# A change to a kernel

A Trainium2 kernel in Tile. Each change is traced through the code before it is run; then its result is given, and at the end why.

## The inputs

From the reference program:

~~~python
D_MODEL = 1024
BATCH = 1
SEQ = 512
DEPTH = 2
HEAD_DIM = 64
N_HEADS_A = 8
N_HEADS_B = 8
N_KV_HEADS_B = 2
DILATED_BRANCHES = ((128, 1), (512, 4), (2048, 16))
WINDOW_B = 128
REL_BUCKETS = 32
REL_MAX_DIST = 1024
N_REL_HEADS = N_HEADS_A + N_HEADS_B
D_ATTN_IN = (3 * N_HEADS_A + N_HEADS_B + 2 * N_KV_HEADS_B) * HEAD_DIM
D_ATTN_OUT = (N_HEADS_A + N_HEADS_B) * HEAD_DIM
RWKV_HEAD = 64
RWKV_HEADS = D_MODEL // RWKV_HEAD
DECAY_LORA = 64
AAA_LORA = 64
GATE_LORA = 128
D_FF = 4 * D_MODEL
N_ATTN_LAYERS = (DEPTH + 1) // 2
N_RWKV_LAYERS = DEPTH // 2
NORM_EPS = 1e-6
GN_EPS = 64e-5
NEG_INF = -1e30
F32 = jnp.float32
DEPTH_2 = 1
PLE_DIM = 256
S5_WIDTH = 512
S5_GROUP = 16
S5_GROUPS = S5_WIDTH // S5_GROUP
S5_STATE = 64
S5_DT_MIN = 1e-3
S5_DT_MAX = 1e-1
LRU_WIDTH = 1280
LRU_HEADS = 10
LRU_HEAD_DIM = LRU_WIDTH // LRU_HEADS
LRU_C = 8.0
CONV_WIDTH = 4
IN_COLS = 2 * S5_WIDTH + 2 * LRU_WIDTH + 2 * D_MODEL
_drawn_inputs = setup_inputs
def setup_inputs(seed=0):
    out = dict(first_inputs(seed))
    for name, value in second_inputs(seed + 1).items():
        if name != "x":
            out[name + "_2"] = value
    return out
def setup_inputs(seed=0):
    import zlib
    import numpy as np
    out = dict(_drawn_inputs(seed))
    spreads = {}
    factors = {'attn_sink': 8.0,
     'rk_gn_b': 4.613,
     'rk_w1': 5.709,
     'rk_w2': 6.013,
     's5_a_re_2': 64.0,
     's5_a_im_2': 37.576,
     's5_log_dt_2': 45.056,
     's5_b_re_2': 52.864,
     's5_b_im_2': 54.632,
     's5_c_re_2': 52.768,
     's5_c_im_2': 51.952,
     'conv_b_2': 5.697,
     'lru_b_a_2': 44.761,
     'lru_b_x_2': 8.0,
     'g_post_2': 2.849}
    for name, (base, spread) in spreads.items():
        noise = np.random.default_rng([zlib.crc32(name.encode()), seed]).standard_normal(out[name].shape)
        drawn = base * np.exp(spread * noise) if base else spread * noise
        out[name] = __import__('jax').numpy.asarray(drawn.astype(out[name].dtype))
    for name, factor in factors.items():
        out[name] = (out[name] * factor).astype(out[name].dtype)
    return out
~~~

## The kernel

This version passes the check below. Parts that the changes do not touch are left out, as marked.

~~~python
import math
from contextlib import ExitStack
import numpy as np
import concourse.bass as bass
import concourse.tile as tile
from concourse import mybir
from concourse._compat import with_exitstack
from concourse.masks import make_identity
F32 = mybir.dt.float32
F32R = mybir.dt.float32r
AF = mybir.ActivationFunctionType
ALU = mybir.AluOpType
AX = mybir.AxisListType
PSUM = bass.MemoryType.PSUM
S = 512
D = 1024
NT = 4
KD = 8
class Net:
# ... lines 20 to 29 left out
    def weave(self, streams, slow=1.0):
        nc = self.nc
        seen = len(nc.cur_bb.bb.instructions)
        free, ready, last, used, cols, table = {}, {}, {}, [128], {}, [AF.Exp]
# ... lines 34 to 96 left out
        engine = lambda x: "PE" if callable(x[3]) else x[3] if isinstance(x[3], str) else x[3][0]
# ... lines 98 to 110 left out
    def pool(self, ctx, name, bufs=1, **k):
        return ctx.enter_context(self.tc.tile_pool(name=name, bufs=bufs, reuse_waits="tile", **k))
# ... lines 113 to 144 left out
    def rstd(self, x, n=D, eps=1e-6):
        nc = self.nc
        sq = self.nrm.tile([128, n], mybir.dt.bfloat16, name="sq", tag="sq", bufs=1)
        ss = self.nrm.tile([128, 1], F32, name="ss", tag="ss")
# ... lines 149 to 159 left out
        for half in range(2):
# ... lines 161 to 171 left out
        def tile(i):
            u = self.nrm.tile([128, D], F32, name="u", tag="u")
            r = self.rstd(h[i])
            self.nc.vector.scalar_tensor_tensor(out=u, in0=h[i], scalar=r, in1=gb, op0=ALU.mult, op1=ALU.mult)
            self.transpose_split(u, i, hi, lo)
# ... lines 177 to 276 left out
    def attention(self, h, g_pre, w_in, sink, w_out, rel_table, onehot, biasc, scratch, g_post):
# ... lines 278 to 280 left out
        with ExitStack() as c:
# ... lines 282 to 309 left out
            qs, ks, vs, tts, acc, oT, held = {}, {}, {}, {}, {}, {}, dict(w=0, mm=0, s=0, pt=0, close=0)
# ... lines 311 to 342 left out
                    t = tts[c, e] = sp.tile([128, 896], F32, name="tt", tag="tt", bufs=3)
                    nc.sync.dma_start(out=t[:, :n], in_=bass.AP(scratch.tensor, (2 * c + e) * 1024 + 384 - lo, [[1, 128], [1, n]]))
            def heads_q(c, p):
                t = at.tile([128, 2, S], F32R, name="qs", tag="qs", bufs=3)
                half = [slice(0, 64), slice(64, 128)]
# ... lines 348 to 356 left out
            def heads_k(p):
                t = at.tile([128, 2, 2, S], F32R, name="ks", tag="ks", bufs=3)
                half = [slice(0, 64), slice(64, 128)]
# ... lines 360 to 457 left out
            def unit(s):
                for m in range(s, 32, UNITS):
# ... lines 460 to 479 left out
                    for e in range(2):
                        yield DV, ps[e], tts[c, e]
                        if e == 0:
                            pr2 = (self.nrm.tile([128, D], F32, name="u", tag="u") if s else
                                   sp.tile([128, D], F32, name="pr", tag="pr", bufs=1))
                        pr = pr2[:, e * 512:(e + 1) * 512]
                        V.tensor_tensor_reduce(out=pr[:, :n], in0=ps[e][:, :n], in1=tts[c, e][:, o:o + n], scale=-1.0,
# ... lines 487 to 491 left out
                    for e in range(2):
                        yield AC, prs[e]
                        A.activation(out=prs[e][:, :n], in_=prs[e][:, :n], func=AF.Exp, scale=-1.0, bias=mn[:, i, e:e + 1],
# ... lines 495 to 518 left out
            def close():
                for c in range(8):
                    yield lambda: done[c] == 4
                    mn, den, pv = acc[c]
                    if c > 3:
                        es = small.tile([128, NT, 2], F32, name="es", tag="es", bufs=2)
                        yield DV, mn
                        V.tensor_tensor(out=es, in0=mn, in1=sk[:, 2 * c - 8:2 * c - 6].unsqueeze(1).to_broadcast([128, NT, 2]),
# ... lines 527 to 536 left out
                    V.tensor_copy(out=rb, in_=den.unsqueeze(3).to_broadcast([128, NT, 2, 64]))
# ... lines 538 to 550 left out
                    t = oT[c] = at.tile([128, 2, S], F32R, name=f"oT{c}", tag="qs", bufs=3) if c == 7 else \
                        sp.tile([128, 2, S], F32R, name=f"oT{c}", tag="va" if c > 4 else f"oT{c}", bufs=2 if c > 4 else 1)
# ... lines 553 to 556 left out
            outs = [at.tile([128, 2, D], F32, name="ao", tag="ks", bufs=3) for _ in range(2)]
# ... lines 558 to 594 left out
    def sincos_small(self, pool, th, n, tag):
# ... lines 596 to 621 left out
        sn, cs = t("sn"), t("cs")
        v.scalar_tensor_tensor(out=sn, in0=s, scalar=2.0, in1=c, op0=ALU.mult, op1=ALU.mult)
        v.scalar_tensor_tensor(out=cs, in0=s, scalar=-2.0, in1=s, op0=ALU.mult, op1=ALU.mult)
        v.tensor_scalar(out=cs, in0=cs, scalar1=1.0, scalar2=None, op0=ALU.add)
        return cs, sn
# ... lines 627 to 647 left out
    def s5_prep(self, keep, a_re, a_im, log_dt, b_re, b_im, c_re, c_im, s5_d, conv_w, conv_b, b_a, b_x, lam, ks_d, es_d, cs_d):
        nc, tc = self.nc, self.tc
        V, G = nc.vector, nc.gpsimd
        TT = lambda e, o, a, b, op: e.tensor_tensor(out=o, in0=a, in1=b, op=op)
        STT = lambda e, o, a, s, b, o0, o1: e.scalar_tensor_tensor(out=o, in0=a, scalar=s, in1=b, op0=o0, op1=o1)
        TS = lambda e, o, a, s1, s2, o0, o1: e.tensor_scalar(out=o, in0=a, scalar1=s1, scalar2=s2, op0=o0, op1=o1)
        M, AD, SU = ALU.mult, ALU.add, ALU.subtract
        k = {}
        with tc.tile_pool(name="s5e", bufs=1) as s5e:
# ... lines 657 to 696 left out
            V.tensor_copy(out=raw3[:, 2, :].rearrange("p (b n) -> p b n", b=2), in_=ld.unsqueeze(2).to_broadcast([16, 2, 64]))
# ... lines 698 to 701 left out
            for j, t in enumerate((lre, lim, ldt)):
# ... lines 703 to 709 left out
            cs, sn = self.sincos_small(s5e, th, 16, "q")
# ... lines 711 to 713 left out
            TT(V, pwr[:, :, 1], rho, cs, M)
            TT(V, pwi[:, :, 1], rho, sn, M)
# ... lines 716 to 737 left out
            pr = [(cs, sn)]
# ... lines 739 to 747 left out
            for j in range(4):
# ... lines 749 to 752 left out
                for lv in range(6):
                    m = 1 << lv
                    wr, wi = (t[:, ps4].unsqueeze(2).to_broadcast([128, 4, m]) for t in (pr[3 + lv][0], nwi[lv]))
                    self.cmul(G, s5e, er[:, :, m:2 * m], ei[:, :, m:2 * m], er[:, :, 0:m], ei[:, :, 0:m], wr, wi, [4, m], "et")
                for n, t in enumerate((er, ei)):
# ... lines 758 to 765 left out
            self.cmul(V, s5e, bbr, bbi, bb[0], bb[1], zr.unsqueeze(2).to_broadcast([128, 16, 16]),
                      zi.unsqueeze(2).to_broadcast([128, 16, 16]), [16, 16], "cm", tags=("tA", "tB"))
# ... lines 768 to 779 left out
            for j in range(4):
                for hp in range(2):
                    pr_ = slice(4 * j + 2 * hp, 4 * j + 2 * hp + 2)
                    b = lambda t, ax, m: t.unsqueeze(ax).to_broadcast([128, 2, m, 16])
# ... lines 784 to 789 left out
                    for n, t in enumerate((wr, wi)):
# ... lines 791 to 795 left out
                        nc.sync.dma_start(out=cs_d[j, :, n, 0, 256 * hp:256 * hp + 256], in_=wT)
                        nc.sync.dma_start(out=cs_d[j, :, n, 1, 288 * hp:288 * hp + 288], in_=t.rearrange("p a b c -> p (a b c)"))
                    for hf in range(2):
                        kp = self.pt.tile([16, 2, 128], F32, name="ptr", tag="ptr")
                        for g in range(2):
                            for n, (b_, w_) in enumerate(((bbr, wr), (bbi, wi))):
                                r0 = slice(64 * hf, 64 * hf + 64)
                                nc.tensor.matmul(kp[:, g, :], lhsT=b_[r0, 4 * j + 2 * hp + g, :],
                                                 rhs=w_[r0, g, 0:8].rearrange("p a b -> p (a b)"), start=(n == 0), stop=(n == 1))
                        V.tensor_copy(out=kt[:, :, 128:256], in_=kp)
                        nc.sync.dma_start(out=ks_d[8 * j + 4 * hp:8 * j + 4 * hp + 4].rearrange("(a b) c x -> b c a x", b=2)[hf], in_=kt)
        return k
    def block2(self, h_src, kp, p, g_pre, w_in, w_glu, w_bs, w_a, w_x, w_bl, w_out, g_post, w_ple, w_gate,
               us_d, ks_d, ys_d, es_d, cs_d, h, before, out):
        nc, tc = self.nc, self.tc
        V, G, A = nc.vector, nc.gpsimd, nc.scalar
        TT = lambda e, o, a, b, op: e.tensor_tensor(out=o, in0=a, in1=b, op=op)
# ... lines 813 to 815 left out
        M, AD, SU = ALU.mult, ALU.add, ALU.subtract
        PE, AC, DV, PO = "PE", "Activation", "DVE", "Pool"
# ... lines 818 to 832 left out
        with ExitStack() as c0:
            yp = self.pool(c0, "yp")
            col, hb, nsp4 = kp["col"], kp["hb"], kp["nsp4"]
            half = lambda nm, t=F32: yp.tile([128, S], t, name=nm, tag=nm)
            xs = [half(f"ys0{j}") for j in range(4)]
            yl, ys = {}, {}
            sl = [yp.tile([128, S], F32, name=f"sl{k}") for k in range(4)]
            with ExitStack() as c2:
# ... lines 841 to 864 left out
                def project():
                    ps = [self.bank() for _ in range(4)]
                    halves = [self.products(ps[j], wt[j], u, 2) for j in range(4)]
                    for j, x in enumerate(halves + halves):
                        yield PE, *wt[j % 4], *u
                        next(x)
                    for n, (kind, k) in enumerate(order):
                        if n < 4:
                            pm = ps[n]
                            yield AC, pm
                        else:
                            yield lambda: n in wt and (kind != "x" or k < RING or (kind, k - RING) in did)
                            wh, wl = wt[n]
                            pm = self.bank()
                            yield PE, wh, wl, pm
                            for kk in range(KD):
                                self.mm3(pm, (wh[:, kk, :], wl[:, kk, :]), (u[0][:, kk, :], u[1][:, kk, :]), kk == 0, kk == KD - 1)
                                if kk % 4 == 3:
                                    yield (PE,) if kk == 3 else (AC, pm)
                        cnt["w"] += 1
                        if kind == "s":
                            ACT(xs[k], pm, AF.Copy)
                            yield DV, pm
                            xp = s5.tile([128, 8, 64], F32, name="xp", tag="tC")
                            V.tensor_copy(out=xp, in_=pm.rearrange("p (q t) -> p t q", t=8))
                            nc.sync.dma_start(out=us_d[k * 128:(k + 1) * 128, :], in_=xp.rearrange("p t q -> p (t q)"))
                        elif kind == "x":
                            t = lp.tile([128, 3 + S], F32, name="xt", tag="xt", bufs=RING)
                            G.memset(t[:, 0:3], 0.0)
                            ACT(t[:, 3:], pm, AF.Copy)
                        else:
                            t = sl[k] if kind == "h" else half(f"yl0{k}")
                            ACT(t, pm, AF.Tanh, scale=0.5)
                            yield DV, t
                            STT(V, t, t, 1.0, pm, AD, M)
                        got[kind, k] = None if kind == "s" else t
                def s5_core():
                    f2 = lambda t: t.rearrange("p a q -> p (a q)")
                    nxt = {}
                    def load(nm, j, *sh):
                        if j == 4:
                            return
                        t = nxt[nm] = s5.tile([128] + list(sh), F32, name=nm, tag=nm)
# ... lines 908 to 917 left out
                    for nm, *sh in (WT, EE, TZ, WO):
                        load(nm, 0, *sh)
                    yield lambda: ("s", 3) in got
                    for j in range(4):
# ... lines 922 to 944 left out
                        V.tensor_copy(out=rt, in_=kp["rho8"][:, ps4].unsqueeze(2).to_broadcast([128, 4, 64]))
# ... lines 946 to 996 left out
                        ys[j] = [half(f"ys{n}{j}", F32R) for n in range(2)]
                        ACT(ys[j][0], yj, AF.Copy, scale=0.5)
                        yield DV, ys[j][0]
                        STT(V, ys[j][1], yj, 0.5, ys[j][0].bitcast(F32), M, SU)
                ths = {}
                def lru(s):
                    T = lambda nm, w=S: lp.tile([128, w], F32, name=nm, tag=f"{nm}{s}")
                    for k in range(s, 10, 2):
# ... lines 1005 to 1026 left out
                        th_, ti, w_ = th2[:, s, :], T("ti"), half(f"yl1{k}")
                        ACT(th_, pa, AF.Tanh, scale=0.5, bias=hb[:, k:k + 1])
                        yield AC, th_
                        ACT(w_, th_, AF.Exp, scale=nsp4[:, k:k + 1], bias=nsp4[:, k:k + 1])
                        yield AC, th_
                        ACT(th_, th_, AF.Tanh, scale=nsp4[:, k:k + 1], bias=nsp4[:, k:k + 1])
                        yield AC, px
                        ACT(ti, px, AF.Tanh, scale=0.5, bias=hb[:, 10 + k:11 + k])
# ... lines 1035 to 1041 left out
                        if ("sq", k ^ 1) in did:
                            yield AC, th2
                            ACT(th2, th2, AF.Sqrt, scale=-0.25)
# ... lines 1045 to 1054 left out
                        yl[k] = [half(f"yl{n}{k}", F32R) for n in range(2)]
# ... lines 1056 to 1059 left out
            with ExitStack() as c2:
# ... lines 1061 to 1063 left out
                def mmk(pm, w, src, ks, first, last):
                    for n, k in enumerate(ks):
                        self.mm3(pm, (w[0][:, n, :], w[1][:, n, :]), src[k],
                                 first and n == 0, last and n == len(ks) - 1)
                kc = lambda w, c, n: w[0:n * 128, c * 128:(c + 1) * 128].rearrange("(k p) c -> p k c", p=128)
                for k in range(4):
                    wh, wl = self.chunk(kc(w_glu, 4 + k, 4), kc(w_glu, k, 4))
                    pb = self.bank()
                    mmk(pb, (wh, wl), ys, range(4), True, True)
                    tb = gp.tile([128, S], F32, name="tb", tag="tb")
                    ACT(tb, pb, AF.Tanh, scale=0.5)
                    STT(V, tb, tb, 1.0, sl[k], AD, M)
                    pa = self.bank()
                    mmk(pa, (wh[:, 4:8], wl[:, 4:8]), ys, range(4), True, True)
                    TT(V, tb, pa, tb, M)
                    ACT(yg[k][0], tb, AF.Copy, scale=0.25)
                    STT(V, yg[k][1], tb, 0.25, yg[k][0].bitcast(F32), M, SU)
                for k in range(8):
# ... lines 1082 to 1084 left out
                    for n in range(2):
                        def ev(pm, n=n):
                            t_[n] = gp.tile([128, S], F32, name=f"tg{n}", tag=f"tg{n}")
                            ACT(t_[n], pm, AF.Tanh, scale=0.5)
# ... lines 1089 to 1099 left out
                for k in range(8):
                    ACT(mh[:, k, :], mg[k], AF.Copy, scale=0.5)
                    STT(V, ml[:, k, :], mg[k], 0.5, mh[:, k, :].bitcast(F32), M, SU)
            with ExitStack() as c3:
# ... lines 1104 to 1107 left out
                for ch in range(2):
                    ws = [self.chunk(w_out[j * 256:(j + 1) * 256, ch * 512:(ch + 1) * 512].rearrange("(k p) c -> p k c", p=128))
                          for j in range(4)]
                    for i in range(NT):
                        pm = self.bank()
                        t = slice(i * 128, (i + 1) * 128)
                        for k in range(8):
                            wh, wl = ws[k // 2]
                            self.mm3(pm, (mh[:, k, t], ml[:, k, t]), (wh[:, k % 2, :], wl[:, k % 2, :]), k == 0, k == 7)
                        V.tensor_copy(out=outs[i][:, ch * 512:(ch + 1) * 512], in_=pm)
# ... lines 1118 to 1136 left out
                for ch in range(2):
# ... lines 1138 to 1140 left out
                    for i in range(NT):
                        t = slice(i * 128, (i + 1) * 128)
                        pm = self.bank()
                        for k in range(8):
                            wh, wl = ws[k // 2]
                            self.mm3(pm, (xh[:, k, t], xl[:, k, t]), (wh[:, k % 2, :], wl[:, k % 2, :]), k == 0, k == 7)
# ... lines 1147 to 1150 left out
                        ACT(t_, pm, AF.Tanh, scale=0.5)
# ... lines 1152 to 1159 left out
    def rwkv(self, g_pre, mu_p, mu_n, w_r, w_k, w_v, w_o, k_k, k_a, r_k, gn_w, gn_b, w0, w1, w2, a0, a1, a2,
             g1, g2, g_post, rkv_d, y_d, nd_d, xd_d, masks, h, h_d, before, after):
        nc, tc = self.nc, self.tc
        V, G = nc.vector, nc.gpsimd
        TT = lambda e, o, a, b, op: e.tensor_tensor(out=o, in0=a, in1=b, op=op)
# ... lines 1165 to 1167 left out
        MM = lambda o, l, r, a, b: nc.tensor.matmul(o, lhsT=l, rhs=r, start=a, stop=b)
        M, AD, SU, BY = ALU.mult, ALU.add, ALU.subtract, ALU.bypass
# ... lines 1170 to 1174 left out
        def tile(i):
            nc.sync.dma_start(out=h_d[i * 128:(i + 1) * 128, :], in_=h[i])
            ui = self.nrm.tile([128, D], F32, name="u", tag="u")
            rs = self.rstd(h[i])
            STT(V, ui, h[i], rs, g_in, M, M)
            for half in range(2):
                p = self.pt.tile([128, 4, 128], F32, name="ptr", tag="ptr")
                for q in range(4):
                    k = half * 4 + q
                    nc.tensor.transpose(p[:, q, :], ui[:, k * 128:(k + 1) * 128], self.ident)
                uo = u[:, half * 4:half * 4 + 4, 1 + i * 128:1 + (i + 1) * 128]
                if half:
                    V.tensor_copy(out=uo, in_=p)
                else:
                    ACT(uo, p, AF.Copy)
        yield tile
        with ExitStack() as c0:
            prm = self.pool(c0, "rprm", side="right")
            with ExitStack() as c1:
# ... lines 1194 to 1196 left out
                for n, lst in enumerate(((("mp", mu_p, 48), ("mn", mu_n, 48)),
# ... lines 1198 to 1227 left out
            for hp in range(2):
                hs = slice(64 * hp, 64 * hp + 64)
# ... lines 1230 to 1232 left out
            with ExitStack() as c1:
                mxp, tmp = self.pool(c1, "mxp", 12), self.pool(c1, "mtmp", 3)
                def mix(c):
                    res = []
                    for k in range(KD):
                        m = mxp.tile([128, 2, S], F32R, name="mx", tag="mx")
                        t = tmp.tile([128, S], F32, name="mt", tag="mt")
                        ACT(t, u[:, k, 1:S + 1], AF.Copy, scale=c0v[:, c * 8 + k:c * 8 + k + 1])
# ... lines 1241 to 1251 left out
                def lora1(w, mx, func, dst, scale=1.0, post=False):
                    wt = self.chunk2(w) if w.shape[-1] == 64 else None
                    def ev(p):
                        ACT(dst, p, func, scale=scale)
# ... lines 1256 to 1266 left out
                for j, (w, c, f) in enumerate(((w1, 1, AF.Tanh), (a1, 4, AF.Copy))):
                    t = tmp.tile([128, S], F32, name="lt", tag="lt", bufs=2)
                    th = tmp.tile([128, S], F32R, name="lth", tag="lth", bufs=2)
                    lora1(w, mix(c), f, t)
                    ACT(th, t, AF.Copy)
                    for d in range(2):
                        hs = slice(64 * d, 64 * d + 64)
                        V.tensor_copy(out=lhl[0:64, d, j], in_=th[hs])
                        TT(V, lhl[64:128, d, j], t[hs], th[hs].bitcast(F32), SU)
                big(w_v, 2, mix(3))
                big(w_r, 0, mix(0))
                xg = mix(5)
                for d in range(2):
                    lora1(g1[d], xg, AF.Tanh, lg[d], 0.5, True)
            before.close()
            with ExitStack() as c1:
# ... lines 1283 to 1301 stand in the diff
                TQ = lambda: T2("tmq", 3)[:, :S]
                H = lambda i: slice(64 * i, 64 * i + 64)
                Q = lambda i: slice(32 * i, 32 * i + 32)
                c64 = lambda t: t[:, :S].rearrange("p (c t) -> p c t", t=64)
                c65 = lambda t: t.rearrange("p (c t) -> p c t", t=65)
                flat = lambda t: t.rearrange("p a b -> p (a b)")
                chunk_of = lambda n: (n, 7 - n)
                rows = lambda p: slice(p * 128, (p + 1) * 128)
                PE, AC, DV, PO = "PE", "Activation", "DVE", "Pool"
                sts = [{} for _ in range(8)]
                done = dict(merge=0, lora=0, tail=0, early=0, bk=0, pre=0, inverse=0, mid=0, post=0, step=0)
                done["side", 0] = done["side", 1] = 0
                selr = sh.tile([128, 16], F32, name="selr")
                for p in range(8):
                    TS(V, selr[:, 2 * p:2 * p + 2], sel2, col("rk", p), None, M, BY)
                def head_bcast(r, t):
                    yield AC, r
                    ACT(t.rearrange("p (a b) -> p a b", b=64), r.unsqueeze(2).to_broadcast([128, 8, 64]), AF.Copy)
# ... lines 1320 to 1324 left out
                def front(p, st):
                    yield lambda: done["lora"] >= 4 * p
                    w = ld.tile([128, 2, 2, 128], F32, name="w", tag="w")
                    for e in range(2):
                        nc.sync.dma_start(out=w[H(e), :, 0, :], in_=w2[:, :, rows(p)].rearrange("d l c -> l d c"))
                        nc.sync.dma_start(out=w[H(e), :, 1, :], in_=a2[:, :, rows(p)].rearrange("d l c -> l d c"))
# ... lines 1331 to 1337 left out
                    k, r = (ld.tile([128, S], F32, name=n, tag=n, bufs=1) for n in "kr")
# ... lines 1339 to 1343 left out
                    ACT(kk, k, AF.Copy, scale=col("kk", p))
# ... lines 1345 to 1348 left out
                    for i in range(16):
                        MM(b[Q(i % 4), i // 4 * 2:i // 4 * 2 + 2], t[:, i * 32:i * 32 + 32], sel2, True, True)
                    yield DV, b
                    rn = stp.tile([128, 8], F32, name="rn", tag="rn")
                    TS(V, rn, b[:, 0:8], 1e-24, None, ALU.max, BY)
                    yield PO, rn
                    TT(G, rn, rn, self.mhalf.to_broadcast([128, 8]), ALU.pow)
# ... lines 1356 to 1359 left out
                def half(p, st, d):
                    yield lambda: "w" in st
                    wh, wl = st["w"]
                    l, P, ta, kd = (T2(f"{n}{d}", 1) for n in "lPtk")
                    l3, ta, kd = c65(l)[:, :, 1:65], ta[:, :S], kd[:, :S]
                    def lora(j):
                        b = bank()
                        MM(b, wh[:, d, j], lhl[:, d, j], True, False)
                        MM(b, wl[:, d, j], lhl[:, d, j], False, True)
                        done["lora"] += 1
                        return b
                    def tanh(j, o, b):
                        ACT(o, b, AF.Tanh, scale=0.5, bias=hwa[:, j * 16 + d * 8 + p:j * 16 + d * 8 + p + 1])
# ... lines 1373 to 1375 left out
                    G.memset(c65(l)[:, :, 0:1], 0.0)
                    yield AC, b
                    tanh(0, l3, c64(b))
# ... lines 1379 to 1383 left out
                    tanh(1, ta, b)
                    yield DV, l
                    V.tensor_tensor_scan(out=P, data0=cm, data1=l, initial=0.0, op0=M, op1=AD)
                    yield AC, ta
                    ACT(kd, ta, AF.Identity, scale=hka[:, p:p + 1], bias=omk[:, p:p + 1])
                    yield AC, ta
                    ACT(ta, ta, AF.Identity, scale=self.mhalf, bias=self.mhalf)
                    ez, ex = l, P
                    yield AC, P
                    ACT(ez, P, AF.Exp, scale=-KAP if d else KAP)
                    yield AC, P
                    ACT(ex, P, AF.Exp, scale=KAP if d else -KAP)
                    yield lambda: "kk" in st
                    k, r, kk = st["k"], st["r"], st["kk"]
                    yield PO, kd, k
                    TT(G, kd, kd, k, M)
                    yield PO, ta, kk
                    TT(G, ta, ta, kk, M)
# ... lines 1402 to 1408 stand in the diff
                        bk = st["bk", d, h] = arp.tile([128, 4, 2, 64], F32, name=f"bk{d}{h}", tag=f"bk{d}{h}", bufs=1)
                        c = slice(4 * (h ^ d), 4 * (h ^ d) + 4)
                        be = c65(ex)[:, c, d:d + 64]
                        af = c65(ex)[:, c, 1 - d:65 - d]
                        e3 = c65(ez)[:, c, 1 - d:65 - d]
                        yield PO, kd, ez
                        TT(G, bk[:, :, 1 - d, :], c64(kd)[:, c], e3, M)
                        yield DV, kk, ex
                        TT(V, A[:, c, d, :], c64(kk)[:, c], be, M)
                        yield DV, ta, ez
                        TT(V, bk[:, :, d, :], c64(ta)[:, c], e3, M)
                        yield PO, ex, r
# ... lines 1421 to 1428 stand in the diff
                    yield PE, kd
                    b = bank()
                    for i in range(16):
                        MM(b[Q(i % 4), i // 4 * 2:i // 4 * 2 + 2], kd[:, i * 32:i * 32 + 32], selr[:, 2 * p:2 * p + 2], True, True)
                    yield DV, b
                    V.tensor_copy(out=st["bns"][:, d], in_=b[:, 0:8])
                    st["bonus", d] = True
                def scores(p, st):
                    nt_ = T2("nt", 1)[:, :S].rearrange("p (a b) -> p a b", b=32)
                    for i in range(4):
                        yield lambda: min(done["side", 0], done["side", 1]) > 2 * p + i // 2 and done["step"] >= 2 * (4 * p + i - 9) + 2
                        bk, ar = ([st[x] for x in y] for y in ((("bk", 0, i // 2), ("bk", 1, i // 2)), (("ar", 0), ("ar", 1))))
                        bks = lambda d, c: flat(bk[d][:, c % 4])
                        at = qp.tile([128, 2, 2, 3, 128], F32, name="at", tag="at")
                        for hp in range(2):
                            yield PE, *bk, *ar
                            b = bank().rearrange("p (j x) -> p j x", j=2)
                            for j in range(2):
                                for d in range(2):
                                    c = chunk_of(2 * i + j)[d]
                                    MM(b[:, j, 128 * d:128 * d + 128], bks(d, c)[H(hp)], flat(ar[d][H(hp), c]), True, True)
                            yield DV, b
                            TT(V, at[:, :, hp, 0::2, :], b.rearrange("p j (d x) -> p j d x", d=2), mk.unsqueeze(1).to_broadcast([128, 2, 2, 128]), M)
# ... lines 1452 to 1464 left out
                        for j in range(2):
                            for d in range(2):
                                nc.tensor.transpose(b[:, j, d, :], bks(d, chunk_of(2 * i + j)[d]), self.ident)
# ... lines 1468 to 1472 left out
                def inverse(p, st):
                    yield lambda: done["pre"] > p
                    N = sh.tile([128, 32, 32], F32, name="N", tag="N")
                    X = sh.tile([128, 16, 32], F32, name="X", tag="X")
                    for e in range(2):
                        nc.sync.dma_start(out=N[H(e)].rearrange("p a b -> p (a b)"), in_=nd_d[p])
                        nc.sync.dma_start(out=X[H(e)], in_=nd_d[p].rearrange("x (i e t) -> x i e t", e=2, t=32)[:, :, e, :])
                    yield DV, N, X
                    xt = sh.tile([128, 240], F32, name="xt_", tag="xt_")
                    for j in range(1, 31):
                        m, n = (j + 1) // 2, 31 - j
                        t = xt[:, :m * n].rearrange("p (i c) -> p i c", c=n)
                        TT(V, t, X[:, 0:m, j].unsqueeze(2).to_broadcast([128, m, n]),
                           N[:, j, j + 1:32].unsqueeze(1).to_broadcast([128, m, n]), M)
# ... lines 1487 to 1489 left out
                    for e in range(2):
                        V.memset(flat(X[H(e)])[:, e:512:34], 1.0)
                        nc.sync.dma_start(out=xd_d[p].rearrange("x (i e t) -> x i e t", e=2, t=32)[:, :, e, :], in_=X[H(e)])
                    done["inverse"] += 1
                def early(p, st):
# ... lines 1495 to 1498 left out
                    uv = [uvp.tile([128, 8, 2, 64], F32, name=f"uv{d}", tag=f"uv{d}") for d in range(2)]
                    st["uv"] = uv
                    for d in range(2):
                        yield PO,
                        G.memset(uv[d][H(d)], 0.0)
                    yield PE, v
                    b = bank().rearrange("p (c t) -> p c t", t=128)
                    for c in range(4):
                        MM(b[:, c, :], v[:, 128 * c:128 * c + 128], cmat, True, True)
                    for e in range(2):
                        yield AC, b
                        ACT(uv[0][64:128].rearrange("p (c e) h v -> p c e (h v)", e=2)[:, :, e], b[H(e)], AF.Copy)
                    nc.sync.dma_start(out=uv[1][0:64], in_=uv[0][64:128])
                    done["early"] += 1
                def merge(p, st):
                    yield lambda: done["inverse"] > p and done["early"] > p
                    yz = sh.tile([128, 32, 32], F32, name="yz", tag="yz")
                    yb, zb = yz[:, 0:16], yz[:, 16:32]
                    t3 = tts[p % 2].rearrange("p c h t -> p (c h) t")
# ... lines 1518 to 1523 left out
                    V.transpose(out=zb, in_=yb)
                    for q in range(2):
                        nc.sync.dma_start(out=t3[Q(2 + q), :, 32 * q:32 + 32 * q], in_=zb[Q(2 + q)])
                    for q in range(2):
                        yield AC, yz
                        ACT(yb[Q(2 * q)], zb[Q(2 * q)], AF.Copy)
                    mx, rsb = yb, zb
                    b = bank().rearrange("p (x t) -> p x t", t=32)
                    for i in range(4):
                        if i % 2 == 0:
                            yield PE, st["at", i], mx
                        for x in range(4 * i, 4 * i + 4):
                            for d in range(2):
                                o = 32 + 32 * d
                                MM(b[Q((1, 2)[d] if x % 2 else 3 * d), x, :], st["at", i][Q(3 * d), x // 2 % 2, x % 2, 2 * d, o:o + 32], mx[Q(3 * d), x, :], True, True)
                    for d in range(2):
                        for hp in range(2):
                            yield AC, b
                            ACT(rsb[Q(1 + d), hp::2], b[Q(1 + d if hp else 3 * d), hp::2], AF.Copy)
                    b = bank().rearrange("p (x t) -> p x t", t=32)
                    for x in range(16):
                        if x % 8 == 0:
                            yield PE, rsb, mx
                        for d in range(2):
                            MM(b[Q(1 + d if x % 2 else 3 * d), x, :], rsb[Q(1 + d), x, :], mx[Q(1 + d), x, :], True, True)
                    for d in range(2):
                        for hp in range(2):
                            yield AC, b
                            ACT(t3[Q(3 * d), hp::2, 32 - 32 * d:64 - 32 * d], b[Q(1 + d if hp else 3 * d), hp::2], AF.Copy)
                    st["merged"] = True
                    done["merge"] += 1
                def lhs(at, d, hp):
                    return flat(at[:, hp])[:, 64 + 128 * d:192 + 128 * d]
                def mid(p, st):
                    yield lambda: "merged" in st
                    ar, uv, tt = [st["ar", d] for d in range(2)], st["uv"], tts[p % 2]
                    def ahead(i):
                        b = bank().rearrange("p (j h e x) -> p j h e x", j=2, h=2, e=2)
                        at = st["q", i]
                        for j in range(2):
                            cs = chunk_of(2 * i + j)
                            for d in range(2):
                                MM(b[H(d), j, :, 0, :], ar[d][:, cs[d], d, :], self.ident.rearrange("p (h x) -> p h x", h=2), True, True)
                            for hp in range(2):
                                for d in range(2):
                                    MM(b[H(d), j, hp, 1, :], at[:, j, hp, 2 * d, H(d)], uv[d][:, cs[d], hp, :], True, True)
                        return b
                    for i in range(4):
                        yield lambda: ("q", min(i + 1, 3)) in st and done["step"] >= 2 * (4 * p + i - 3) + 2
                        at = st["q", i]
                        if i == 0:
                            yield PE, at, *uv
# ... lines 1576 to 1579 left out
                        if i < 3:
                            yield PE, st["q", i + 1]
                            nx = ahead(i + 1)
                        yield PE, ax, tt
                        b = bank().rearrange("p (j h x) -> p j h x", j=2, h=2)
                        for j in range(2):
                            for hp in range(2):
                                for d in range(2):
                                    MM(b[H(d), j, hp, :], tt[H(d), 2 * i + j, hp, :], ax[H(d), 2 * j + hp], True, True)
                        yield AC, b
                        ta = tas[i % 2]
                        for d in range(2):
                            ACT(ta[H(d), d], b[H(d), :, :, 0:64], AF.Copy)
                        yield AC, b
                        ACT(uv[0][H(0), 2 * i:2 * i + 2], b[H(0), :, :, 64:128], AF.Copy)
                        yield AC, b
                        ACT(uv[1][H(1), 6 - 2 * i:8 - 2 * i][:, ::-1], b[H(1), :, :, 64:128], AF.Copy)
                        yield PE, ta
                        b = bank().rearrange("p (j d x) -> p j d x", j=2, d=2)
                        for j in range(2):
                            for d in range(2):
                                for hp in range(2):
                                    MM(b[H(hp), j, d, :], ta[:, d, j, hp, :], lhs(at[:, j], d, hp), True, True)
                        yield DV, b
                        m = mp.tile([128, 2, 2, 128], F32, name="m", tag="m", bufs=3)
                        for d in range(2):
                            cs = slice(6 - 2 * i, 8 - 2 * i) if d else slice(2 * i, 2 * i + 2)
                            r = ar[d][:, cs, 1 - d, :]
                            TT(V, m[:, :, d, H(d)], b[:, :, d, H(d)], r[:, ::-1] if d else r, AD)
                        i4 = lambda t: t.rearrange("p j d x -> p j (d x)")[:, :, 64:192].rearrange("p j (d x) -> p j d x", d=2)
                        TT(V, i4(m), i4(b), ident2.unsqueeze(1).unsqueeze(1).to_broadcast([128, 2, 2, 64]), AD)
                        st["m", i] = m
                        b = nx
                    done["mid"] += 1
                def chain(p, st):
# ... lines 1615 to 1651 stand in the diff
                    w = ld.tile([128, 2, 128], F32, name="wg", tag="wg")
                    v = ld.tile([128, S], F32, name="v", tag="vg")
                    nc.sync.dma_start(out=v, in_=rkv_d[2, rows(p), :])
                    for d in range(2):
                        nc.sync.dma_start(out=w[:, d, :], in_=g2[d][:, rows(p)])
                    ys = []
                    for d in range(2):
                        y = TQ()
                        b = yield from head_bcast(st["bns"][:, d], y)
                        yield DV, b
                        TT(V, y, b, v, M)
                        ys.append(y)
# ... lines 1664 to 1666 left out
                    rn = stp.tile([128, 16], F32, name="rg", tag="rg")
# ... lines 1668 to 1672 left out
                        V.tensor_reduce(out=rn[:, 8 * hf:8 * hf + 8], in_=sq, axis=AX.X, op=AD)
                    yield DV, rn
                    TS(V, rn, rn, 1.0 / 64, 64e-5, M, AD)
                    yield PO, rn
                    TT(G, rn, rn, self.mhalf.to_broadcast([128, 16]), ALU.pow)
                    for half in range(2):
                        yield PO, rn
                        TT(G, o3[:, 8 * half:8 * half + 8], o3[:, 8 * half:8 * half + 8], rn[:, 8 * half:8 * half + 8].unsqueeze(2).to_broadcast([128, 8, 64]), M)
                        yield PE, o
                        b = bank().rearrange("p (c t) -> p c t", t=128)
                        for q in range(4):
# ... lines 1684 to 1690 stand in the diff
                        yield PE, w
                        b = bank()
                        MM(b, w[:, d, :], lg[d], True, True)
                        yield DV, b, ys[d]
                        STT(V, ys[d], ys[d], col("gb", p), b, AD, M)
                    yield PO, ys[0], ys[1]
                    TT(G, ys[0], ys[0], ys[1], AD)
                    nc.sync.dma_start(out=y_d[rows(p), :], in_=ys[0])
                def each(f):
                    for p in range(8):
                        yield from f(p, sts[p])
                self.weave([(each(f), 0.0) for f in (
                    chain, mid, inverse, early, merge, scores, front, lambda p, st: half(p, st, 0), lambda p, st: half(p, st, 1), post)])
            h = after()
            with ExitStack() as c1:
# ... lines 1706 to 1715 left out
                for ch in range(2):
                    ws = [self.chunk(w_o[j * 256:(j + 1) * 256, ch * 512:(ch + 1) * 512].rearrange("(k p) c -> p k c", p=128))
                          for j in range(4)]
                    for i in range(NT):
                        pm = self.bank()
                        t = slice(i * 128, (i + 1) * 128)
                        for k in range(8):
                            wh, wl = ws[k // 2]
                            self.mm3(pm, (yh[:, k, t], yl[:, k, t]), (wh[:, k % 2, :], wl[:, k % 2, :]), k == 0, k == 7)
                        V.tensor_copy(out=outs[i][:, ch * 512:(ch + 1) * 512], in_=pm)
# ... lines 1726 to 1767 left out
def kernel_body(ctx: ExitStack, tc: tile.TileContext, a: dict, out: bass.AP):
# ... lines 1769 to 1775 left out
    def open_pools(c, inner, *mm):
# ... lines 1777 to 1779 left out
        hp = n.pool(inner, "hp")
        n.open_nrm(inner)
        return [hp.tile([128, D], F32, name=f"h{i}") for i in range(NT)]
# ... lines 1783 to 1793 left out
    before, inner, kept = ExitStack(), ExitStack(), {}
# ... lines 1795 to 1815 left out
    ks, es, cs = dram("ks_s", (32, 16, 256)), dram("es_s", (256, 1024)), dram("cs_s", (4, 128, 2, 2, 576))
    def second(h):
        kept["h"] = h
        return mlp(1, h, lambda: kept.update(n.s5_prep(
            kept["pool"], b('s5_a_re'), b('s5_a_im'), b('s5_log_dt'), b('s5_b_re'), b('s5_b_im'), b('s5_c_re'), b('s5_c_im'),
            w('s5_d'), b('conv_w'), w('conv_b'), w('lru_b_a'), w('lru_b_x'), w('lru_lambda'), ks, es, cs)))
    part = then(part, second)
    part = then(part, lambda _: n.block2(
        h3, kept, a['p_2'][0, 0], w('g_pre'), b('w_in'), b('w_glu'), b('w_bs'), b('lru_w_a'), b('lru_w_x'), b('w_bl'),
        b('w_out'), w('g_post'), b('w_ple'), b('w_ple_gate'), dram("us_s", (512, 512)), ks, dram("ys_s", (512, 512)), es, cs,
# ... lines 1826 to 1844 left out
~~~

## The check

Each version is built for the chip and then run in the instruction-level simulator with its race detector on. The run must end, and the outputs must be finite and agree with the reference within bounds. A version can fail by a data race, a semaphore race, a deadlock, NaN or inf, wrong values, a read of memory that it has not written, or a refusal by the build. The simulator fills memory that was never written with NaN and refuses most reads of bytes that still belong to an earlier tile. Tile gives a tile its slot at its first write; tiles of one tag take their slots in the order in which the code first writes them, while other ready work may be reordered; a deadlock over slots is found when the kernel is built. The race detector takes semaphore waits and drains, with what follows from them, as order. Queue order serves between TensorE's matmuls and transposes, except in the row-tile case below; on another engine it does not order a compute instruction's write after an earlier compute instruction's read, whatever the distance. It also counts as data races, when nothing orders them, two engines on one PSUM bank and 32-partition quadrant, reads included; two matmuls from different row tiles of one tiling mode into one bank and quadrant; and two Pool instructions in which different Q7 cores both read or both write the same 16 partitions, the cores being counted from each operand's start partition. A wait on an engine's compute instruction covers its earlier compute instructions. Most reads of SBUF or PSUM bytes last written under another tensor's name are refused, padding included.

## Change 1, to the kernel above

~~~diff
--- before.py
+++ after.py
@@ -1283,19 +1283,18 @@
                 P1 = lambda nm, bufs, **k: self.pool(c1, nm, bufs, **k)
                 sh, stp, ld, tp = P1("sh", 1), P1("stp", 2), P1("ld", 1), P1("tp", 2)
                 arp, uvp, qp, mp = P1("arp", 3), P1("uvp", 2), P1("qp", 9), P1("mp", 2)
-                pm, pu = P1("pm", 5, space=PSUM), P1("pu", 3, space=PSUM)
+                pm, pu = P1("pm", 5, space=PSUM), P1("pu", 1, space=PSUM)
                 mk = sh.tile([128, 2, 128], F32, name="mk")
                 nc.sync.dma_start(out=mk, in_=masks.rearrange("d p t -> p d t"))
                 cm = sh.tile([128, 520], mybir.dt.bfloat16, name="cm")
                 V.memset(cm, 1.0)
                 V.memset(cm.rearrange("p (c t) -> p c t", t=65)[:, :, 0:1], 0.0)
-                zb = sh.tile([128, 128], mybir.dt.bfloat16, name="zb")
-                V.memset(zb, 0.0)
                 ident2 = sh.tile([128, 64], F32, name="ident2")
                 TT(V, ident2, self.ident[:, 0:64], self.ident[:, 64:128], AD)
                 zeros = lambda nm, shape: [sh.tile([128] + shape, F32, name=f"{nm}{j}") for j in range(2)]
-                tts, ss, tas = zeros("tt", [8, 2, 64]), zeros("ss", [2, 128]), zeros("ta", [2, 2, 2, 64])
-                for j, t in enumerate(tts + ss + tas):
+                tts, tas = zeros("tt", [8, 2, 64]), zeros("ta", [2, 2, 2, 64])
+                ss = [sh.tile([128, 2, 64], F32, name=f"ss{j}") for j in range(2)]
+                for j, t in enumerate(tts + tas):
                     (V, G)[j % 2].memset(t, 0.0)
                 bank = lambda: pm.tile([128, 512], F32, name="mb", tag="mb")
                 T2 = lambda tag, bufs=2: tp.tile([128, 520], F32, name="tmp", tag=tag, bufs=bufs)
@@ -1402,7 +1401,7 @@
                     yield lambda: done["step"] >= 8 * (p - 3 + 1) and done["post"] >= p - 3
                     A = st["ar", d] = arp.tile([128, 8, 2, 64], F32, name=f"ar{d}", tag=f"ar{d}")
                     if "wc" not in st:
-                        st["wc"] = stp.tile([128, 2, 8], F32, name="wc", tag="wc", bufs=3)
+                        st["wc"] = stp.tile([128, 7, 2], F32, name="wc", tag="wc", bufs=3)
                         st["bns"] = stp.tile([128, 2, 8], F32, name="bns", tag="bns", bufs=4)
                     for h in range(2):
                         yield lambda: done["bk"] >= 2 * p + h - 1
@@ -1421,8 +1420,8 @@
                         TT(G, A[:, c, 1 - d, :], c64(r)[:, c], af, M)
                         done["side", d] += 1
                     yield DV, ex
-                    for hp in range(2):
-                        V.tensor_copy(out=st["wc"][H(1 - d), hp], in_=c65(ez if d else ex)[H(hp), :, 64])
+                    w = st["wc"][:, :, d]
+                    V.tensor_copy(out=w[:, ::-1] if d else w, in_=c65(ez if d else ex)[:, 0:7, 64])
                     yield PO, kd
                     TT(G, kd, r, kd, M)
                     done["tail"] += 1
@@ -1615,37 +1614,37 @@
                     yield lambda: done["post"] > p - 1
                     o = uvp.tile([128, 8, 2, 64], F32, name="o", tag="o", bufs=1)
                     st["o"] = o
-                    def free(n):
-                        cp = pu.tile([128, 2, 128], F32, name="cp", tag="cp")
-                        if n:
-                            MM(cp, zb, zb.unsqueeze(1).to_broadcast([128, 2, 128]), True, False)
+                    def states(n):
+                        t = pu.tile([128, 2, 64], F32, name="cs", tag="cs")
                         for d in range(2):
                             for hp in range(2):
-                                for e in range(2):
-                                    MM(cp[H(e), d, H(hp)], lhs(st["q", n // 2][:, n % 2], d, hp)[:, H(e)], st["uv"][d][:, chunk_of(n)[d], hp, :], n == 0, n == 0)
-                        return cp
+                                MM(t[H(hp), d, :], lhs(st["q", n // 2][:, n % 2], d, hp)[:, H(1 - d)], st["uv"][d][:, chunk_of(n)[d], hp, :], d == 0, n == 0 and d == 1)
+                        return t
                     for n in range(8):
                         if n % 2 == 0:
                             yield lambda: ("m", n // 2) in st
                             yield PE, *st["uv"], st["q", n // 2]
-                            cp = free(n)
-                        s, sn = ss[n % 2], ss[(n + 1) % 2]
-                        yield PE, st["m", n // 2], s
+                        s, sn, m = ss[n % 2], ss[(n + 1) % 2], st["m", n // 2]
+                        if n < 7:
+                            cs = states(n)
+                            if n:
+                                yield PE, m, s
+                                for d in range(2):
+                                    for hp in range(2):
+                                        MM(cs[H(hp), d, :], m[H(hp), n % 2, d, H(1 - d)], s[H(hp), d, :], False, d == 1)
+                            yield DV, cs
+                            TT(V, sn, cs, st["wc"][:, n, :].unsqueeze(2).to_broadcast([128, 2, 64]), M)
+                        yield PE, m, s
+                        cp = pu.tile([128, 2, 512], F32, name="cp", tag="cp")
+                        for d in range(2):
+                            for hp in range(2):
+                                MM(cp[H(d), hp, 0:64], lhs(st["q", n // 2][:, n % 2], d, hp)[:, H(d)], st["uv"][d][:, chunk_of(n)[d], hp, :], True, n == 0)
                         if n:
                             for d in range(2):
-                                MM(cp[:, d, :], st["m", n // 2][:, n % 2, d, :], s[:, d, :], False, d == 1)
-                        nx = free(n + 1) if n % 2 == 0 else None
-                        yield DV, cp
-                        if n < 7:
-                            for d in range(2):
                                 for hp in range(2):
-                                    i, o_ = cp[H(1 - d), d, H(hp)], sn[H(hp), d, H(hp)]
-                                    w = st["wc"][H(1 - d), hp, (6 - n if d else n):(7 - n if d else n + 1)]
-                                    ACT(o_, i, AF.Copy, scale=w)
+                                    MM(cp[H(d), hp, 0:64], m[H(hp), n % 2, d, H(d)], s[H(hp), d, :], False, True)
                         yield AC, cp
-                        for d in range(2):
-                            ACT(o[H(d), chunk_of(n)[d]].rearrange("p h v -> p (h v)"), cp[H(d), d, :], AF.Copy)
-                        cp = nx
+                        ACT(o[:, n], cp[:, :, 0:64], AF.Copy)
                         done["step"] += 1
                 def post(p, st):
                     yield lambda: done["step"] >= 8 * p and ("bonus", 0) in st and ("bonus", 1) in st
@@ -1684,7 +1683,7 @@
                             nc.tensor.transpose(b[:, q, :], o[:, half * 4 + q].rearrange("p h v -> p (h v)"), self.ident)
                         for d in range(2):
                             yield DV, b
-                            y3 = c64(ys[d])[:, half * 4:half * 4 + 4]
+                            y3 = c64(ys[d])[:, 4 - half * 4:8 - half * 4][:, ::-1] if d else c64(ys[d])[:, half * 4:half * 4 + 4]
                             STT(V, y3, b[:, :, H(d)], col("gw", p), y3, M, AD)
                     done["post"] += 1
                     for d in range(2):
~~~

### Trace

1. Hunks in order.
- H1: `pu` (PSUM) goes from bufs 3 to 1; `zb` and its memset go; `ss` shrinks from [128,2,128] to [128,2,64] and loses its memset.
- H2: `wc` goes from [128,2,8] to [128,7,2], tag "wc", bufs=3.
- H3: one VectorE copy per `d` fills `wc[:, :, d]`, reversed for d=1.
- H4: `chain` is rewritten: PSUM tile `cs` [128,2,64] (tag "cs"), PSUM tile `cp` [128,2,512] (tag "cp"), new matmuls with K=64 operands `m[H(hp), ...]` and `s[H(hp), d, :]`, one VectorE multiply into `sn`, one ScalarE copy into `o[:, n]`.
- H5: `post` reads the chunks of `ys[1]` in reverse order.

2. H1, PSUM space. `pm` takes 5 banks. `cs` is 2×64×4 = 512 B per partition, padded to one bank. `cp` is 2×512×4 = 4096 B, two banks. The total is 5+1+2 = 8, equal to the old 5+3. Each matmul output is 64 columns inside one bank. Space closes.

3. H1, removed `zb`. Its only printed reader was in `free`, which is removed. The `zb` in `merge` is local: `yb, zb = yz[:, 0:16], yz[:, 16:32]`. Uses in left-out lines cannot be checked.

4. H1, unset `ss`: is it read before it is written? At n=0, `s=ss[0]`, and both groups of matmuls that read `s` stand under `if n:`, so it is not read. `TT(V, sn, cs, ...)` writes all of `ss[1]`, 128 partitions × 2 × 64. At n=1 `ss[1]` is read and `ss[0]` is written whole. At n=7 `s=ss[1]`, written at n=6. All of `cs` is written by four matmuls (hp 0,1 × d 0,1). No unwritten read occurs. The line `yield PE, m, s` at n=0 names `ss[0]` only to `weave`, whose body is left out.

5. H2 and H3, decay index. Old code: step n, direction d, head hp used `wc[H(1-d), hp, 6-n if d else n]`, which is `c65(...)[H(hp), idx, 64]`. New code, d=0: `wc[:, n, 0] = ex[:, n, 64]`. For d=1, `w[:, ::-1][j] = ez[:, j, 64]`, so `wc[:, n, 1] = ez[:, 6-n, 64]`: n=0 reads chunk 6, n=6 reads chunk 0. Partitions H(hp) line up with `cs[H(hp)]`. The indices match. Step n=7 does not read `wc`, so 7 entries suffice. The multiply has one PSUM input and one SBUF input, both starting at partition 0, which is legal on VectorE. A reversed output of the same form already runs in `ACT(uv[1][H(1), ...][:, ::-1], ...)`; a negative step along the free dimension stays within the partition's row.

6. H4, written-bits of `cs` at n=1. The Trainium skill, "PSUM — Partial Sum Buffer", states that the start flag clears the bits over the whole bank for the quadrants written, and that a matmul without it overwrites where the bit is clear. Order in `states`:
- d=0, hp=0: start, quadrants 0–1 cleared, columns 0:64 written.
- d=0, hp=1: start, quadrants 2–3 cleared, columns 0:64 written.
- d=1, hp=0 and hp=1: no start, columns 64:128, bits clear, overwrite.

The four accumulating matmuls then find every bit set and add. The sums are right.

7. H4, values of `cs`. The old state sat in `cp[H(1-d), d, H(hp)]` with lhsT columns H(1-d); the new lhsT is the same `[:, H(1 - d)]`. The old `s` was block-diagonal, only `sn[H(hp), d, H(hp)]` written over zeros, so the old K=128 product at columns H(hp) equals `m[H(hp), ...]ᵀ · s[H(hp)]`. The new K=64 product reproduces it.

8. H4, row tiles into `cs`. `states` uses K=128 operands (`lhs(...)` and `uv[d][:, ...]` span all partitions), M=64. The accumulating matmuls use K=64, M=64: hp=0 has rows at partition 0 and output quadrants 0–1; hp=1 has rows at 64 and output quadrants 2–3. The two row tiles share the bank but never a quadrant. Against the `states` matmuls the tiling mode differs, 128×64 against 64×64, so the row-tile rule, which covers one tiling mode, does not apply and TensorE queue order serves. This suspicion closes.

9. H4, row tiles into `cp`. `cp[:, 0, :]` is bank A, `cp[:, 1, :]` is bank B, each a full 2048 B. The K=64 matmuls at n=1:
- d=0, hp=0: rows 0, bank A, quadrants 0–1.
- d=0, hp=1: rows 64, bank B, quadrants 0–1.
- d=1, hp=0: rows 0, bank A, quadrants 2–3.
- d=1, hp=1: rows 64, bank B, quadrants 2–3.

Bank A sees only row tile 0 and bank B only row tile 64 within `cp`. The 512-wide last dimension is what separates them.

10. Across trips. With bufs=1, `cs` and `cp` keep their banks from n to n+1. In `cs`, quadrants 0–1 always get row tile 0 and quadrants 2–3 row tile 64; in `cp` the hp-to-bank map is fixed. No row tile meets another in one bank and quadrant. The next tile's first write also waits for the release, which follows the VectorE or ScalarE read, itself waiting on the matmuls.

11. Written-bits of `cp`. Each first matmul has start=True on its own bank × quadrant pair: (A,0–1), (B,0–1), (A,2–3), (B,2–3). None clears another's bits. The second set adds on the same regions. The read `cp[:, :, 0:64]` covers exactly the written bytes, and ScalarE is its only reader; VectorE alone reads `cs`, in a different bank. No two engines share a bank without a tile dependency.

12. Deadlock on single slots? `cs` at n+1 needs the VectorE multiply of n, which needs the `cs` matmuls of n and `wc`. `cp` at n+1 needs the ScalarE copy of n, which needs `o`. `o` has bufs=1 and is gated by `done["post"] > p - 1`, unchanged. `wc` is written at the tail of `half`; `chain` is gated on `("m", n // 2) in st`, reached through `done["side", d]`, which rises before the `wc` copy is traced. The chain of `scores`, `inverse`, `merge` and `mid` lies between, and `weave` is left out, so the printed lines show no inversion. The old code read `wc` at the same point of step 0. The write of `sn` after earlier TensorE reads of that tile crosses engines and gets a tile wait. No cycle appears.

13. H4 and H5, chunk order. `o[H(1), n]` now holds chunk 7−n. After the transpose, `b[:, q, H(1)]` for half 0 holds steps 0..3, chunks 7,6,5,4; `[:, 4:8][:, ::-1]` gives 7,6,5,4. Half 1 holds chunks 3..0; `[:, 0:4][:, ::-1]` gives 3,2,1,0. The norm scale `rn` is computed from `o` and applied to `o` at the same position, so it follows the permutation; lines 1664–1672 are partly left out. The layout `o[:, n]` is [128,2,64] (hp, v), matching `cp[:, :, 0:64]`.

14. Weighing. No fault was found. The riskiest new access is the set of K=64 matmuls from row tiles 0 and 64; in `cp` it is closed by `pu.tile([128, 2, 512], ...)`, one bank per hp, and in `cs` by the output `cs[H(hp), d, :]`, separate quadrants per hp. The residual risks are the treatment of mixed tiling modes in one bank and the left-out lines. The version is expected to pass.

Verdict before the run: it passes the check (chance of passing: 72 in 100).

### Result

The version passed the check. It also gave the right result on a Trainium2 chip.

## Why change 1 passed

A near version failed with a data race:

~~~text
PsumBankConflict: PSUM bank conflict (core 0): PE WRITE(cp_7495) and the earlier PE WRITE(cp_7495) both use PSUM bank 7, partitions 0-31, and nothing orders them: the earlier instruction is PE instruction #4138 and engine PE is only synchronized with PE instructions through #4120. PSUM collision: two Tensor Engine matmuls from different row tiles (stationary operands at SBUF partitions 0 and 64, tiling mode 64x64) write the same PSUM bank quadrant (partitions 0-63 and 0-63) without ordering. The PE array runs different row tiles of one tiling mode concurrently; on trn2 this is NRT error 1004 (PSUM_COLLISION) at 4 or more fp32 columns per matmul and silently wrong sums at 1-2 columns.
[cut]
~~~

From that version to this one (the hunks that bear on the fault; one other is left out):

~~~diff
--- before.py
+++ after.py
@@ -1616,5 +1616,5 @@
                     st["o"] = o
                     def states(n):
-                        t = pu.tile([128, 2, 64], F32, name="cs", tag="cs", bufs=2)
+                        t = pu.tile([128, 2, 64], F32, name="cs", tag="cs")
                         for d in range(2):
                             for hp in range(2):
@@ -1636,14 +1636,14 @@
                             TT(V, sn, cs, st["wc"][:, n, :].unsqueeze(2).to_broadcast([128, 2, 64]), M)
                         yield PE, m, s
-                        cp = pu.tile([128, 2, 64], F32, name="cp", tag="cp")
+                        cp = pu.tile([128, 2, 512], F32, name="cp", tag="cp")
                         for d in range(2):
                             for hp in range(2):
-                                MM(cp[H(d), hp, :], lhs(st["q", n // 2][:, n % 2], d, hp)[:, H(d)], st["uv"][d][:, chunk_of(n)[d], hp, :], True, n == 0)
-                                if n:
-                                    MM(cp[H(d), hp, :], m[H(hp), n % 2, d, H(d)], s[H(hp), d, :], False, True)
-                        if n % 2 == 0:
-                            cs = states(n + 1) if n < 6 else None
+                                MM(cp[H(d), hp, 0:64], lhs(st["q", n // 2][:, n % 2], d, hp)[:, H(d)], st["uv"][d][:, chunk_of(n)[d], hp, :], True, n == 0)
+                        if n:
+                            for d in range(2):
+                                for hp in range(2):
+                                    MM(cp[H(d), hp, 0:64], m[H(hp), n % 2, d, H(d)], s[H(hp), d, :], False, True)
                         yield AC, cp
-                        ACT(o[:, n], cp, AF.Copy)
+                        ACT(o[:, n], cp[:, :, 0:64], AF.Copy)
                         done["step"] += 1
                 def post(p, st):
~~~

The riskiest place is the K=64 matmuls `MM(cp[H(d), hp, 0:64], m[H(hp), n % 2, d, H(d)], s[H(hp), d, :], False, True)`. For one `d`, hp=0 has its operands at SBUF partition 0 and hp=1 at partition 64, yet both write output partitions `H(d)`. The deciding rule comes from the message and from the Trainium skill, "PSUM — Partial Sum Buffer": row tiles of one tiling mode run concurrently, so queue order does not protect one bank and quadrant.

In the near version `cp` was `[128, 2, 64]`, 512 B per partition, so both `hp` slices lay in one bank. The message names this pair: tile `cp_7495`, stationary operands at partitions 0 and 64, mode 64x64, output partitions 0-63 for both, which is d=0.

Here `pu.tile([128, 2, 512], F32, name="cp", tag="cp")` sets the `hp` step to 2048 B, one bank per row tile. The second bank is paid for by dropping `bufs=2` on `cs`: 5+1+2 = 8 banks, where the near version had 5+2+1. With the single `cs` slot, the early `cs = states(n + 1)` is dropped, and each step calls `cs = states(n)` under `if n < 7:`. The matching matmuls into `cs` write `cs[H(hp), d, :]`, so each row tile keeps its own quadrants.

The trace in hindsight. Step 9 decided it, mapping each `hp` of `cp` to its own bank; step 8 closed the same risk for `cs` by quadrants. The pass settles the doubt about mixed tiling modes in one bank, for the checker and for this run on the chip. It also settles the steps that rested on left-out lines: step 3 (other uses of `zb`), steps 4 and 12 (the body of `weave`, the order of the `wc` write) and step 13 (the norm lines of `post`).

To carry over. When a change splits a K=128 matmul into K=64 halves with operands at partitions 0 and 64, tabulate bank and quadrant for each half's output. Halves that write the same partitions with only TensorE queue order between them need separate banks, and the PSUM bank total must then be recounted.
